# Transformer trunk: gated spatial mixing, banded attention, and two block-multiplied feed-forward layers

A Trainium2 kernel in Tile, and a series of changes to it. Each change is traced through the code, then its result is given.

The attention part runs 128 blocks `s`, eight key blocks for each of 16 heads: `score` handles one key block, and `value` follows `LAG = 2` blocks later. Around `value` every block takes `n` steps from the generator `fill`, which projects `q`, `k` and `v` of the next pair of heads in `heads()`. One pair is 144 steps, six `operand` halves of 24, and `stage` and `stage_v` copy finished operands into the places the heads read. Work given to `put_off` waits in `pending` until the modelled clock, which `tick` advances by 0.216 µs for a 512-column matmul, reaches its time. Waits between engines and DMAs are derived from the order in which Python traces the accesses, so a read traced before its write waits for nothing.

## The inputs

The reference program's inputs, by name, type and shape:

~~~text
x: float32 [1, 1024, 1024]
a_norm_g: float32 [1, 1024]
a_w_in: float32 [1, 1024, 2048]
a_v_norm_g: float32 [1, 1024]
a_w_s: float32 [1, 8, 128, 128]
a_b_s: float32 [1, 8, 128]
a_w_out: float32 [1, 1024, 1024]
kv_norm_g: float32 [1024]
w_kv: float32 [1024, 2048]
b_norm_g: float32 [1, 1024]
b_w_q: float32 [1, 1024, 1024]
b_rel_bias: float32 [1, 16, 257]
b_w_o: float32 [1, 1024, 1024]
f_norm_g: float32 [2, 1024]
f_w_in: float32 [2, 1024, 5632]
f_conv_w: float32 [2, 3, 5632]
f_conv_b: float32 [2, 5632]
f_w_down: float32 [2, 2816, 1024]
final_norm_g: float32 [1024]
~~~

## The kernel

This version passes the check below. Parts that the changes do not touch are left out, as marked.

~~~python
from contextlib import ExitStack
from itertools import cycle
import numpy as np
import concourse.bass as bass
import concourse.tile as tile
from concourse import mybir
from concourse._compat import with_exitstack
F32 = mybir.dt.float32
F32R = mybir.dt.float32r
AF = mybir.ActivationFunctionType
ALU = mybir.AluOpType
AX = mybir.AxisListType
PSUM = bass.MemoryType.PSUM
DRAM = bass.MemoryType.DRAM
P = 128
T = 1024
D = 1024
H = 512
KD = D // P
NB = T // P
FF = 2816
NF = FF // P
NP = NF // 2
NH = 16
START = 58
LAG = 2
EPS = 1e-6
NEG = -1e30
C_AG, C_VG, C_KVG, C_BG, C_FG = 0, 8, 16, 24, 32
C_CW = 48
C_CB = C_CW + 2 * 3 * 2 * NF
C_B256 = C_CB + 2 * 2 * NF
C_N = C_B256 + NH
def f32(ap):
    return ap.bitcast(F32)
@with_exitstack
def trunk(ctx: ExitStack, tc: tile.TileContext, x, a_win, a_wv, a_wst, a_bs, a_wout, w_kv, w_q, w_o,
          f_win, f_wdown, bias, cst, consts, fgain, out):
    nc = tc.nc
    V, S, G = nc.vector, nc.scalar, nc.gpsimd
# ... lines 41 to 43 left out
    def tick(n=H):
        clock[0] += max(n / 2400, 0.107) + 0.0025
        if inside[0]:
            return
        inside[0] = True
        while pending and pending[0][0] <= clock[0]:
            pending.pop(0)[2]()
        inside[0] = False
    def put_off(us, fn):
        pending.append((clock[0] + us, len(pending), fn))
        pending.sort(key=lambda e: e[0])
    def catch_up():
        while pending:
            pending.pop(0)[2]()
    cp = ctx.enter_context(tc.tile_pool(name="cp", bufs=1))
    yp = ctx.enter_context(tc.tile_pool(name="yp", bufs=16))
    wp = ctx.enter_context(tc.tile_pool(name="wp", bufs=4))
    dp = ctx.enter_context(tc.tile_pool(name="dp", bufs=1, space=DRAM))
    psum = {}
    def open_psum(n, bufs, small=4):
        psum["ctx"], psum["n"] = ExitStack(), n
        psum["a"] = psum["ctx"].enter_context(tc.tile_pool(name="pj", bufs=bufs, space=PSUM, reuse_waits="tile"))
        open_small(small)
    def open_small(bufs=4):
        psum["s"] = psum["ctx"].enter_context(tc.tile_pool(name="sm", bufs=bufs, space=PSUM, reuse_waits="tile"))
    raws = {}
    def open_raw(bufs):
        raws["ctx"] = ExitStack()
        raws["p"] = raws["ctx"].enter_context(tc.tile_pool(name="wr", bufs=bufs, reuse_waits="tile"))
    def new_raw(shape, name="raw"):
        return raws["p"].tile(shape, F32, tag="raw", name=name)
    def open_places():
        psum["ctx"], psum["turn"] = ExitStack(), ExitStack()
        psum["up"], psum["gate"] = [None] * 2, [None] * 2
        for i, ctx, side in ((0, "ctx", "right"), (1, "turn", "left")):
            pool = psum[ctx].enter_context(tc.tile_pool(name=f"pl{i}", bufs=1, space=PSUM, side=side, reuse_waits="tile"))
            for n in ("up", "gate"):
                psum[n][i] = pool.tile([P, T], F32, tag=n, name=n)
        psum["banks"] = cycle([psum["gate"][1][:, hs] for hs in halves])
    def close_psum():
        psum["ctx"].close()
    def psA(name):
        return psum["a"].tile([P, psum["n"]], F32, tag="ps", name=name)
    def psS(name):
        if "banks" in psum:
            return next(psum["banks"])
        return psum["s"].tile([P, H], F32, tag="ps", name=name)
    cc = cp.tile([P, C_N], F32, name="cc")
    ident = cp.tile([P, P], F32, name="ident")
    ones = cp.tile([P, P], F32, name="ones")
    mhalf = cp.tile([P, NB], F32, name="mhalf")
    nc.sync.dma_start(ident, consts[:, 0:P])
    nc.scalar.dma_start(cc, cst)
    G.memset(ones, 1.0)
    G.memset(mhalf, -0.5)
    def col(c):
        return cc[:, c:c + 1]
    def split(hi, lo, src, eng=V):
        behind[S] = S.copy(hi, src)
        return eng.tensor_tensor(lo, src, f32(hi), op=ALU.subtract)
    class Halves:
        def __init__(self, tiles):
            self.tiles = [t.rearrange("p (k c) -> p k c", c=P) for t in tiles]
        def __getitem__(self, i):
            return self.tiles[i[1] // 4][i[0], i[1] % 4, i[2]]
    def new_w():
        return wp.tile([P, H], F32R, tag="whi", name="whi"), wp.tile([P, H], F32R, tag="wlo", name="wlo")
    def load_w(src, gain=None, pool=None, new=None, lo=None):
        raw = new_raw([P, KD, P])
        nc.sync.dma_start(raw, src)
        if gain is not None:
            with tc.issue_after(behind[G].ins):
                G.tensor_tensor(raw, raw, cc[:, gain:gain + KD].unsqueeze(2).broadcast_to([P, KD, P]), op=ALU.mult)
        if pool:
            w = tuple(pool.tile([P, T], F32R, tag=n, name=n).rearrange("p (k c) -> p k c", c=P) for n in ("whi", "wlo"))
# ... lines 119 to 121 left out
        for i in range(2):
            split(*ws[i], raw.rearrange("p k c -> p (k c)")[:, halves[i]], lo if lo and i else V)
        return tuple(Halves(t) for t in zip(*ws))
    def proj(ps, w, xs):
        for _ in products(ps, w, xs, range(KD), KD - 1):
            pass
    def products(ps, w, xs, ks, last):
        wh, wl = w
# ... lines 130 to 144 left out
    def rstd_of(sums, n, pool):
        v = pool.tile([P, NB], F32, tag="st", name="st")
        r = pool.tile([P, NB], F32, tag="st", name="st")
        behind["mean"] = V.tensor_scalar(v[:, :n], sums, 1.0 / D, EPS, op0=ALU.mult, op1=ALU.add)
        behind[G] = G.tensor_tensor(r[:, :n], v[:, :n], mhalf[:, :n], op=ALU.pow)
        return r
    def spread(r, pool):
        dg = pool.tile([P, 4, P], F32, tag="f", name="dg")
        V.tensor_tensor(dg, ident.unsqueeze(1).broadcast_to([P, 4, P]),
                        r[:, 0:4].unsqueeze(2).broadcast_to([P, 4, P]), op=ALU.mult)
        bc = psS("bc")
        nc.tensor.matmul(bc, ones, dg.rearrange("p a b -> p (a b)"), start=True, stop=True)
        return bc
    accs = [2]
    def square_sum(acc, h, m, pool, cs=slice(0, H), apart=False):
        if m < 2:
            acc.append(pool.tile([P, H], F32, tag="acc", name="acc", bufs=accs[0]))
            S.activation(acc[m], h, AF.Square)
            return
        sq = pool.tile([P, H], F32, tag="f", name="sq")
# ... lines 165 to 183 left out
    def new_y():
        return yp.tile([P, H], F32R, tag="yh", name="yh"), yp.tile([P, H], F32R, tag="yl", name="yl")
    def norm_tile(h, bc, k, gain, pool):
        y = pool.tile([P, H], F32, tag="f", name="y")
# ... lines 188 to 197 left out
        def __init__(self, parts):
            self.parts = parts
        def __getitem__(self, i):
            t = i[1].start // H
            return self.parts[t][i[0], i[1].start - t * H:i[1].stop - t * H]
    def new_h(pool):
        q = {jt: pool.tile([P, 4, H], F32, name="h%d%d" % jt) for jt in ((0, 1), (1, 0), (1, 1), (0, 0))}
        return q, [Row([q[k // 4, t][:, k % 4, :] for t in range(2)]) for k in range(KD)]
    def norm(h, acc, t, gain, ys):
        def scale(r):
            bc = spread(r, npl)
            def tile_k(k):
                ys[t][k] = norm_tile(h[k][:, halves[t]], bc, k, gain, npl)
            for k in range(KD):
                put_off(0.9 * k, lambda k=k: tile_k(k))
        put_off(8.5, lambda: rstd_rows(acc, npl, lambda r: put_off(2.9 if t else 6.0, lambda: scale(r))))
    LEFT = {1: "A11", 2: "A12", 3: "S4", 4: "A22", 5: "S1", 6: "S2", 7: "S3"}
    RIGHT = {1: "B11", 2: "B21", 3: "B22", 4: "T4", 5: "T1", 6: "T2", 7: "T3"}
    tpool, late = {}, []
    def new_x():
        return {n: [None] * 4 for n in ("B12", *RIGHT.values())}
    def new_t():
        return tuple(tpool["p"].tile([P, H], F32R, tag=n, name=n) for n in ("th", "tl"))
# ... lines 221 to 223 left out
            def tile_k(k):
                y = h[k][:, halves[0]]
                V.scalar_tensor_tensor(y, y, col(gain + k), bc, op0=ALU.mult, op1=ALU.mult)
                X["B21" if k >= 4 else "B11"][k % 4] = b = new_y()
                split(*b, y, V if k % 2 else G)
# ... lines 229 to 234 left out
            def ys_of(k):
                return [[h[i][:, hs] for hs in halves] for i in (k, k + 4)]
            def part(n, k, new, y, eng=V):
                X[n][k] = b = new()
                split(*b, y, eng)
            def row(work, parts):
                for k, fn in enumerate(work):
                    fn(k)
                    if k:
                        parts(k - 1)
                parts(len(work) - 1)
            def scaled(k):
                y = h[k][:, halves[1]]
                V.scalar_tensor_tensor(y, y, col(gain + k), bc, op0=ALU.mult, op1=ALU.mult)
            def t1(k):
                (y11, y12), _ = ys_of(k)
                V.tensor_tensor(y11, y12, y11, op=ALU.subtract)
            def t2(k):
                (y11, y12), (y21, y22) = ys_of(k)
                V.tensor_tensor(y12, y22, y12, op=ALU.subtract)
                V.tensor_tensor(y22, y22, y11, op=ALU.subtract)
                G.tensor_tensor(y21, y21, y22, op=ALU.subtract)
# ... lines 257 to 276 left out
    def block_sum(A, n, new, eng):
        if n not in A:
            a, b, op = {"S1": ("A21", "A22", ALU.add), "S2": ("S1", "A11", ALU.subtract),
                        "S3": ("A11", "A21", ALU.subtract), "S4": ("A12", "S2", ALU.subtract)}[n]
            a, b = block_sum(A, a, new, eng), block_sum(A, b, new, eng)
            A[n] = new()
            eng.tensor_tensor(A[n], a, b, op=op)
        return A[n]
    h_ctx = ExitStack()
    hp = h_ctx.enter_context(tc.tile_pool(name="hp", bufs=1, side="right", reuse_waits="tile"))
    npool_ctx = ExitStack()
    npl = npool_ctx.enter_context(tc.tile_pool(name="npl", bufs=3, side="right", reuse_waits="tile"))
    h_all, h = new_h(hp)
    hsave = [dp.tile([KD, P, T], F32, name=f"hsave{i}") for i in range(3)]
    open_psum(H, 4)
    open_raw(3)
    X = new_x()
    with tc.tile_pool(name="a1", bufs=1, reuse_waits="tile") as a1, \
            tc.tile_pool(name="a2", bufs=2, reuse_waits="tile") as a2, \
            tc.tile_pool(name="a8", bufs=8, reuse_waits="tile") as a8:
        ws = a1.tile([P, KD, 2 * P], F32R, name="ws")
        bsb = a1.tile([P, KD, P], F32, name="bsb")
        def load_x(t):
            st = a2.tile([P, 4], F32, tag="xst", name="xst")
            st2 = a2.tile([P, 4, 2], F32, tag="xst2", name="xst2")
            xs = [[a8.tile([P, H], F32, tag="x", name="xt") for j in range(2)] for i in range(4)]
            def load(i, j):
                return nc.sync.dma_start(xs[i][j], x[t * H + i * P:t * H + (i + 1) * P, halves[j]])
            def transpose(k, ps):
                for i in range(4):
                    nc.tensor.transpose(ps[:, i * P:(i + 1) * P], xs[i][k // 4][:, (k % 4) * P:(k % 4 + 1) * P], ident)
                    tick(0)
                (V.tensor_copy if k % 2 else S.copy)(h[k][:, halves[t]], ps)
            def transpose_block(i, j, ps, copy):
                for k in range(4):
                    nc.tensor.transpose(ps[:, k * P:(k + 1) * P], xs[i][j][:, k * P:(k + 1) * P], ident)
                    tick(0)
                copy(h_all[j, t][:, :, i * P:(i + 1) * P], ps.rearrange("p (k c) -> p k c", c=P))
# ... lines 315 to 322 left out
            def stats():
                for i in range(4):
                    for j in range(2):
                        junk = npl.tile([P, H], F32, tag="f", name="sq")
                        S.activation(junk, xs[i][j], AF.Square, accum_out=st2[:, i, j:j + 1])
                V.tensor_reduce(st, st2, axis=AX.X, op=ALU.add)
                return rstd_of(st, 4, npl)
            return load, transpose, transpose_block, part, stats
        def first_rstd(r):
            rb = a2.tile([P, H], F32, tag="rb", name="rb")
            S.copy(rb, spread(r, npl))
            return rb
        class Columns:
            def __init__(self, c):
                self.cs, self.w, self.raw = halves[c], [None] * KD, {}
            def load(self, k, raw=None):
                raw = new_raw([P, 2, H]) if raw is None else raw
                nc.sync.dma_start(raw, a_wv[k * P:(k + 2) * P, self.cs].rearrange("(j p) c -> p j c", p=P))
                self.raw[k], self.raw[k + 1] = raw[:, 0, :], raw[:, 1, :]
            def split(self, k, w=None):
                self.w[k] = w or new_y()
                split(*self.w[k], self.raw[k])
            def early(self, k):
                self.load(k)
                for j in range(2):
                    self.split(k + j, new_w())
# ... lines 349 to 356 left out
        def gate(t, r, rb, cols, between):
            vst = a2.tile([P, 4, 2], F32, tag="vst", name="vst")
            vms = a2.tile([P, 4], F32, tag="vms", name="vms")
            vs, vr = [None] * 2, []
            for c in range(2):
                vs[c] = a2.tile([P, 4, H], F32, tag="v", name="v")
                for n in range(4):
# ... lines 364 to 377 left out
                    junk = npl.tile([P, H], F32, tag="f", name="sq")
# ... lines 379 to 382 left out
            def spatial(g, u):
                vn = npl.tile([P, H], F32, tag="f", name="vn")
                G.tensor_tensor(vn.rearrange("p (n c) -> p n c", c=P), vs[g // 4][:, :, g % 4 * P:(g % 4 + 1) * P],
                                vr[0][:, 0:4].unsqueeze(2).broadcast_to([P, 4, P]), op=ALU.mult)
                vh = a2.tile([P, H], F32R, tag="vh", name="vh")
                vl = a2.tile([P, H], F32R, tag="vl", name="vl")
                split(vh, vl, vn)
                put_off(1.5 + 1.5 * (g == 0), lambda: mix(g, u, vh, vl))
            def mix(g, u, vh, vl):
                s = a2.tile([P, H], F32, tag="s", name="s")
# ... lines 393 to 405 left out
                gh = yp.tile([P, H], F32R, tag="yh", name="gh")
                gl = yp.tile([P, H], F32R, tag="yl", name="gl")
                split(gh, gl, s, G)
                gs[g] = (gh, gl)
            for g in range(KD):
# ... lines 411 to 413 left out
                u = a2.tile([P, H], F32, tag="u", name="u")
                V.tensor_tensor(u, ps, rb[0], op=ALU.mult)
                S.activation(u, u, AF.Gelu_apprx_tanh)
                put_off(5.0 if g == 0 else 0, lambda g=g, u=u: spatial(g, u))
            return gs
        def out_a(t, gs, room=None):
            hs = halves[t]
            acc = []
            for m in range(KD):
                w = load_w(a_wout[m])
                ps = (psS if m == KD - 1 and room else psA)("ops")
                if m == KD - 1 and room:
                    room()
                if m == 0 or m == KD - 1 and room:
                    by_tile(ps, lambda k: tuple(a[:, k, :] for a in w), lambda k: gs[k])
                else:
                    proj(ps, w, gs)
                V.tensor_tensor(h[m][:, hs], ps, h[m][:, hs], op=ALU.add)
                nc.sync.dma_start(hsave[0][m, :, hs], h[m][:, hs])
                square_sum(acc, h[m][:, hs], m, npl)
            return acc
# ... lines 435 to 438 left out
        with tc.manual_schedule(engines={mybir.EngineType.Activation, mybir.EngineType.DVE}):
# ... lines 440 to 450 left out
            for k in (2, 4, 6):
                cols[0].load(k, None if k < 6 else a2.tile([P, 4, H], F32, tag="v", name="raw")[:, 0:2, :])
# ... lines 453 to 457 left out
        def load_ws():
            wsf = new_raw([P, KD, P], "wsf")
            nc.sync.dma_start(wsf, a_wst)
            with tc.issue_after(loaded.ins):
                nc.sync.dma_start(bsb, a_bs.partition_broadcast(P))
            G.memset(wsf[64:P, :, 0:64], 0.0)
            split(ws[:, :, 0:P], ws[:, :, P:], wsf)
        def rest(c, n):
            if c == n == 0:
                def block(i):
# ... lines 468 to 471 left out
                    if i == 3:
                        with tc.issue_after(hi.ins):
                            rs.append(stats())
                for i in range(1, 4):
                    put_off(1.5 * i, lambda i=i: block(i))
            if (c, n) == (1, 0):
                load_ws()
            if (c, n) == (1, 1):
                rb0.append(first_rstd(rs[0]))
        gs = gate(0, lambda: rs[0], rb0, cols, rest)
        load, transpose, _, part, stats = load_x(1)
        for j in range(2):
            for i in range(4):
                load(i, j)
        catch_up()
        rs.append(stats())
        for k in range(KD):
            put_off(2.0 * k, lambda k=k: (transpose(k, psS("xT")), part(k)))
        put_off(16, lambda: rb1.append(first_rstd(rs[1])))
        cols = [Columns(c) for c in range(2)]
        def room():
            cols[0].early(0)
            for k in (2, 4, 6):
                cols[0].load(k)
                for j in range(2):
                    put_off(0.65 * (k + j - 1), lambda k=k + j: cols[0].split(k))
        acc = out_a(0, gs, room)
        catch_up()
        gs = gate(1, lambda: rs[1], rb1, cols, lambda c, n: None)
        catch_up()
        norm_first(h, acc, C_FG, X)
        acc = out_a(1, gs)
# ... lines 504 to 506 left out
    def ffn(l, X):
        gs = {n: dp.tile([P, NP, H], F32, name=f"g{n}{l}") for n in RIGHT.values()}
        ds = {f"S{i}": dp.tile([P, NP, H], F32, name=f"dS{i}{l}") for i in range(1, 5)}
# ... lines 510 to 512 left out
        tpool["p"] = left.enter_context(tc.tile_pool(name=f"tp{l}", bufs=12, reuse_waits="tile"))
        f = {"a": left.enter_context(tc.tile_pool(name=f"fa{l}", bufs=4, reuse_waits="tile"))}
        right = ExitStack()
        rings = {n: cycle([h_all[jt][:, k:k + w, :].rearrange("p k c -> p (k c)") for k in range(0, 4, w)])
                 for n, jt, w in (("s", (0, 0), 1), ("t", (1, 1), 1), ("ds", (1, 0), 1), ("d", (0, 1), 2))}
        def open_right():
            catch_up()
            npool_ctx.close()
            f["S"] = right.enter_context(tc.tile_pool(name=f"fS{l}", bufs=4, side="right", reuse_waits="tile"))
# ... lines 522 to 527 left out
        for j in range(3, NF):
            steps += [(j - (p == 4), p, None) for p in (1, 4, 5, 6, 2, 7, 3)]
        steps.append((NF - 1, 4, None))
        blocks, ready, due = {}, [], []
        state = [{"ps": [psum[n][j % 2] for n in ("up", "gate")], "a": [None, None]} for j in range(NF)]
        def load(j):
            raw = [new_raw([P, KD, P]) for _ in range(2)]
            for i in range(2):
                behind["load"] = nc.sync.dma_start(raw[i], f_win[l, i * NF + j])
            flat = [r.rearrange("p k c -> p (k c)") for r in raw]
            blocks[j] = {f"A{i + 1}{k + 1}": flat[i][:, halves[k]] for i in range(2) for k in range(2)}
        def make():
            n = len(ready)
            j, p, x = steps[n]
            if n in shared:
                ready.append(ready[shared[n]])
                return
            if j not in blocks:
                load(j)
                if j > 2 and j % 2:
                    due.append(j // 2 - 1)
                if j == NF - 1:
                    due.append(j // 2)
            src = block_sum(blocks[j], p if x else LEFT[p], lambda: f["S"].tile([P, H], F32, tag="S", name="S"), V)
            w = new_w()
            split(*w, src)
            ready.append(w)
        def keep(ps):
            s = next(rings["s"])
            behind["s"] = S.copy(s, ps)
            return s
        def conv(j, part):
            src, c = state[j]["ps"][part], part * NF + j
            cw = C_CW + (l * 3) * 2 * NF + c
            state[j]["a"][part] = a = f["a"].tile([P, T], F32, tag="a", name="a")
# ... lines 563 to 566 left out
        def gated(j):
# ... lines 568 to 574 left out
            B = {"B11": b11, "B21": b21, "B22": b22}
# ... lines 576 to 578 left out
            for n, b in B.items():
                nc.sync.dma_start(gs[n][:, q, :], b)
        def down_sums(q):
            rows = [next(rings["d"]) for _ in range(2)]
            with tc.issue_after(behind["load"].ins):
                for i in range(2):
                    nc.sync.dma_start(rows[i], f_wdown[l, (2 * q + i) * P:(2 * q + i + 1) * P, :])
            A = {f"A{n + 1}{k + 1}": rows[k][:, halves[n]] for n in range(2) for k in range(2)}
            for n in ds:
                nc.sync.dma_start(ds[n][:, q, :], block_sum(A, n, lambda: next(rings["ds"]), G))
        for n, (j, p, x) in enumerate(steps):
            if n == plain - 3:
                open_right()
            while len(ready) < min(n + 4, len(steps)) and (len(ready) <= plain or n >= plain - 3):
                make()
            st = state[j]
# ... lines 595 to 606 left out
            ready[n] = True
            while due and not late:
                down_sums(due.pop(0))
            (u1, u2), (g1, g2) = ([ps[:, hs] for hs in halves] for ps in st["ps"])
            product({1: u1, 2: u1, 3: u2, 4: g1, 5: u2, 6: g2, 7: g2}[p], w, X[RIGHT[p]], p in (1, 5))
# ... lines 612 to 615 left out
            elif p == 6:
                st["s2"] = keep(g2)
            if late and p in (1, 5, 6):
                with tc.issue_after(behind["s"].ins):
                    for _ in range(2):
# ... lines 621 to 633 left out
    def down(l, gs, ds, hold, after):
        wd = f_wdown[l].rearrange("(q e p) c -> p q e c", e=2, p=P)
        with tc.tile_pool(name=f"dx{l}", bufs=4, reuse_waits="tile") as dx, \
                tc.tile_pool(name=f"du{l}", bufs=2, side="right", reuse_waits="tile") as du, ExitStack() as entry:
# ... lines 638 to 640 left out
            ready, raw, sets = [], {}, [0]
            end = 4 if l else 1
            def load(p, q):
                n = min(2, NP - q)
                g, d = (dx.tile([P, 2, H], F32, tag="raw", name="raw") if (sets[0] % 4 >= 2) != (sets[0] >= 20) else new_raw([P, 2, H])
                        for _ in range(2))
                sets[0] += 1
                src = {1: wd[:, q:q + n, 0, halves[0]], 2: wd[:, q:q + n, 1, halves[0]],
                       4: wd[:, q:q + n, 1, halves[1]]}
                with tc.issue_after(behind["down"].ins) if sets[0] > 1 else ExitStack():
                    nc.sync.dma_start(d[:, :n, :], src[p] if p in src else ds[LEFT[p]][:, q:q + n, :])
                    behind["down"] = nc.sync.dma_start(g[:, :n, :], gs[RIGHT[p]][:, q:q + n, :])
                for i in range(n):
                    raw[p, q + i] = d[:, i, :], g[:, i, :]
            def make():
# ... lines 656 to 660 left out
                if l and len(ready) == len(steps) - 1:
                    w = tuple(du.tile([P, H], F32R, tag=n, name=n, bufs=1) for n in ("wlh", "wll"))
                w = w or new_w()
                for parts, src in ((w, d), (x, g)):
# ... lines 665 to 667 left out
                    order[S] = behind[S]
                ready.append((w, x))
            order = {}
            s1, acc = [None] * 4, [[], []]
            def whole(p, m, ps, cs=slice(0, H), sums=None):
                (h11, h12), (h21, h22) = ([h[i][:, hs] for hs in halves] for i in (m, m + 4))
                if p == 1:
                    s1[m] = du.tile([P, H], F32, tag="s1", name="s1", bufs=4)
                    S.copy(s1[m], ps)
                    return
                if p in (6, 7):
                    u = du.tile([P, H], F32, tag="u", name="u")
# ... lines 680 to 689 left out
            for n, (p, q) in enumerate(steps):
                while len(ready) < min(n + 4, len(steps)):
                    make()
                if n in range(8, 24, 2):
                    k = n // 2 - 4
                    for hs in halves:
                        nc.sync.dma_start(h[k][:, hs], hold[k, :, hs])
                if n == 24:
                    entry.close()
                b = "a" if p in (1, 2, 5, 3) else "b"
                if n > len(steps) - end:
                    continue
                def tiles(m, todo, cs=slice(0, H)):
                    ps, ms = bank[b][m], slice(m * P, (m + 1) * P)
                    for k in todo:
# ... lines 705 to 733 left out
    def open_h(l):
        nonlocal h_ctx, h_all, h
        h_ctx = ExitStack()
        hp = h_ctx.enter_context(tc.tile_pool(name="hb", bufs=1, side="right", reuse_waits="tile"))
        h_all, h = new_h(hp)
        open_n(l)
    def open_n(l):
        nonlocal npool_ctx, npl
        npool_ctx = ExitStack()
        npl = npool_ctx.enter_context(tc.tile_pool(name=f"nd{l}", bufs=3, side="right", reuse_waits="tile"))
# ... lines 744 to 750 left out
    osave = dp.tile([2, KD, P, T], F32, name="osave")
    rows = [(slice(0, 64), slice(64, P)), (slice(64, P), slice(0, 64))]
    def weights(p, what, pool=None):
        return load_w(w_q[p] if what == "q" else w_kv[p + (KD if what == "v" else 0)],
                      C_BG if what == "q" else C_KVG, pool)
    bt_ctx, b0_ctx = ExitStack(), ExitStack()
    bt = bt_ctx.enter_context(tc.tile_pool(name="bt", bufs=2, reuse_waits="tile"))
    b0 = b0_ctx.enter_context(tc.tile_pool(name="b0", bufs=1, reuse_waits="tile"))
    QE, QS, KM, KS = ([b0.tile([P, T], F32R, name=f"{n}0")] for n in ("qe", "qs", "km", "ks"))
    def constant_rows(c, places):
        oth = rows[c][1]
        for tl, off in ((QE[c], P), (KM[c], P + T)):
            for hs in halves:
                e = places()
                nc.sync.dma_start(e[oth], consts[oth, off + hs.start:off + hs.stop])
                S.copy(tl[oth, hs], e[oth])
    parts = {}
    def operand(p, what, w, t):
        hs = halves[t]
        if t == 0:
            if what == "v":
                parts[p, what] = [b1.tile([P, NB, 64], F32R, tag=f"v{n}", name=f"v{n}") for n in ("hi", "lo")]
            else:
                parts[p, what] = [bt.tile([P, T], F32R, tag=f"t{n}", name=f"t{n}") for n in ("hi", "lo")]
# ... lines 775 to 786 left out
        else:
            vT = b2.tile([P, H], F32, tag="vT", name="vT")
            S.copy(vT, ps)
            put_off(1.2, lambda: transpose_v(vT, t, hi, lo))
    def stage(hd, cs=slice(0, T)):
        p, c = divmod(hd, 2)
        own, oth = rows[c]
        q, k = parts[p, "q"], parts[p, "k"]
        if cs.start == 0:
            G.memset(f32(QE[c][own.stop % P:own.stop % P + 1, :]), 0.0)
        for dst, src in ((KM[c][own], k[0]), (QE[c][own], q[0]), (QS[c][own], q[0]), (QS[c][oth], q[1]),
                         (KS[c][own], k[1]), (KS[c][oth], k[0])):
            nc.sync.dma_start(f32(dst[:, cs]), f32(src[own, cs]))
    def first(what, t):
        for _ in operand(0, what, None, t):
            pass
    wv_ctx = ExitStack()
    wv = wv_ctx.enter_context(tc.tile_pool(name="wv", bufs=1, reuse_waits="tile"))
# ... lines 805 to 809 left out
    constant_rows(0, lambda: wv.tile([P, H], F32, tag="e", name="e", bufs=4))
# ... lines 811 to 826 left out
    LAST = KD - 1
    os_ = [[None] * KD, [None] * KD]
    def psO(name):
        return psum["a"].tile([P, H], F32, tag="po", name=name)
    def psP(name):
        return psum["a"].tile([P, H], F32, tag="pr", name=name)
    def load_o(k, t):
        os_[t][k] = oh, ol = new_y()
        nc.sync.dma_start(f32(oh), osave[0, k, :, halves[t]])
        behind["o"] = nc.sync.dma_start(f32(ol), osave[1, k, :, halves[t]])
    hr = []
    with tc.tile_pool(name="b1", bufs=1, reuse_waits="tile") as b1, \
            tc.tile_pool(name="b2", bufs=2, reuse_waits="tile") as b2, \
            tc.tile_pool(name="b3", bufs=3, reuse_waits="tile") as b3:
        for place, n in ((QE, "qe"), (QS, "qs"), (KM, "km"), (KS, "ks")):
            place.append(b1.tile([P, T], F32R, name=f"{n}1"))
        VH, VL = ([b1.tile([P, NB, P], F32R, name=f"{n}{c}") for c in range(2)] for n in ("vh", "vl"))
        constant_rows(1, lambda: b2.tile([P, H], F32, tag="o", name="e"))
# ... lines 845 to 848 left out
        def heads():
            order = [(p, what) for p in range(1, KD) for what in ("q", "k", "v")]
            w = weights(*order[0])
            for n, (p, what) in enumerate(order):
                nw = weights(*order[n + 1]) if n + 1 < len(order) else None
                for t in range(2):
                    yield from operand(p, what, w, t)
                w = nw
        def transpose_v(vT, t, hi, lo):
# ... lines 858 to 866 left out
        def stage_v(p):
            for dst, src in zip((VH[1], VL[1]), parts[p, "v"]):
                nc.sync.dma_start(f32(dst[:, :, 64:P]), f32(src))
        class Max:
            def __init__(self, hd):
                self.hd, self.c = hd, hd % 2
                self.bt = b2.tile([P, 512], F32, tag="bias", name="bias")
                nc.sync.dma_start(self.bt, bias[hd])
                self.ma = b2.tile([P, NB], F32, tag="ma", name="ma")
                self.mb = b2.tile([P, NB], F32, tag="mb", name="mb")
            def block(self, b):
# ... lines 878 to 884 left out
                junk = b1.tile([P, 2 * P], F32, tag="junk", name="junk")
# ... lines 886 to 892 left out
                if b == NB - 1:
                    V.scalar_tensor_tensor(mb[:, 2:], ma[:, 2:], col(C_B256 + self.hd), mb[:, 2:], op0=ALU.add, op1=ALU.max)
            def row(self):
                row = 64 if self.c == 0 else 0
                ps = psS("mr")
                nc.tensor.transpose(ps[0:NB, 0:P], self.mb, ident)
                tick(0)
                mr = b2.tile([NB, P], F32R, tag="mr", name="mr")
                S.copy(mr, ps[0:NB, 0:P])
                nc.sync.dma_start(f32(QE[self.c][row:row + 1, :]), f32(mr))
        marks = [None] * 3
        class Head:
            def __init__(self, hd, bt, done):
                self.hd, self.c, self.bt, self.done = hd, hd % 2, bt, done
                self.po = [None, None]
                self.p = {}
            def score(self, kb):
                c, bt = self.c, self.bt
                nq = min(5, NB - kb)
                n2 = min(2, nq)
                ks = slice(kb * P, (kb + 1) * P)
                q0 = kb * P
                pf = b3.tile([P, 5 * P], F32, tag="p", name="p")
                n2 *= P
                n = nq * P
                def product(a, b):
                    ps = psS("st")[:, :b - a]
                    cols = slice(q0 + a, q0 + b)
                    nc.tensor.matmul(ps, KM[c][:, ks], QE[c][:, cols], start=True, stop=False)
                    tick(b - a)
                    nc.tensor.matmul(ps, KS[c][:, ks], QS[c][:, cols], start=False, stop=True)
                    tick(b - a)
                    return ps
                near = product(0, n if nq <= 4 else n2)
                marks[0] = V.tensor_tensor(pf[:, :n2], near[:, :n2], bt[:, :n2], op=ALU.add)
                S.activation(pf[:, :n2], pf[:, :n2], AF.Exp)
                if nq > 2:
                    far = near[:, n2:] if nq <= 4 else product(n2, n)
                    S.activation(pf[:, n2:n], far, AF.Exp, bias=col(C_B256 + self.hd))
                ph = b3.tile([P, 5 * P], F32R, tag="ph", name="ph")
                pl = b3.tile([P, 5 * P], F32R, tag="pl", name="pl")
                marks[1] = S.copy(ph[:, :n], pf[:, :n])
                marks[2] = G.tensor_tensor(pl[:, :n], pf[:, :n], f32(ph[:, :n]), op=ALU.subtract)
                self.p[kb] = (ph, pl)
# ... lines 937 to 956 left out
        class Pair:
            def __init__(self, p):
                self.p = p
                self.o, self.den = [None, None], [None, None]
            def done(self, c, t, po):
                own, oth = rows[c]
                if c == 0:
                    self.o[t] = b2.tile([P, H], F32, tag="o", name="o")
                    self.den[t] = b2.tile([P, H], F32, tag="den", name="den")
# ... lines 966 to 969 left out
                o, den, p = self.o[t], self.den[t], self.p
                if p == LAST:
                    os_[t][p] = oh, ol = new_y()
                else:
                    oh, ol = (b1.tile([P, H], F32R, tag=n, name=n) for n in ("oh", "ol"))
                def piece(i):
                    cs = slice(i * P, (i + 1) * P)
                    with tc.issue_after(marks[0].ins):
                        V.reciprocal(den[:, cs], den[:, cs])
                    V.tensor_tensor(o[:, cs], o[:, cs], den[:, cs], op=ALU.mult)
                    if i == 3:
                        split(oh, ol, o)
                        if p < LAST:
                            nc.sync.dma_start(osave[0, p, :, halves[t]], f32(oh))
                            nc.sync.dma_start(osave[1, p, :, halves[t]], f32(ol))
                for i in range(4):
                    put_off(0 if p == LAST else (5.0 if t == 0 else 20.0 if p < LAST - 1 else 0.5) + 2.0 * i, lambda i=i: piece(i))
        for t in range(2):
            first("v", t)
        catch_up()
        close_psum()
        open_psum(H, 2)
        mx = Max(0)
        for b in range(NB):
            put_off(4.0 + 0.8 * b, lambda b=b: mx.block(b))
        put_off(11.2, mx.row)
        fill = heads()
        early = 0
        while pending or early < START:
            next(fill)
            early += 1
        def output(todo):
            for m, load, bank in todo:
                w = load()
                ps = bank("wo")
                yield from products(ps, w, os_[0], range(LAST), None)
                outs.append((m, w, ps))
        outs, head, waiting, ws = [], None, [], {}
        loads = [0, 2, 8, 10, 11, 12]
        mid, end = {2: (0,), 3: (2,), 4: (4,), 5: (6,)}, {2: (1,), 3: (3,), 4: (5,), 5: (7,)}
        for s in range(NH * NB):
            hd, i = divmod(s, NB)
            p, c = divmod(hd, 2)
            if i == 0:
                if c == 0:
                    pair = Pair(p)
                head = Head(hd, mx.bt, pair.done)
                mx = None
            n = 11 if s % 16 < 9 else 7
            if s % 16 == 9:
                n = 144 - 9 * 11 - 6 * 7
            if p == 0:
                n = (144 - early) * (s + 1) // 16 - (144 - early) * s // 16
            if p == LAST:
                if c == i == 0:
                    for _ in fill:
                        pass
                    catch_up()
                n = 5
                if c == 0 and i == LAG:
                    for k in range(LAST):
                        load_o(k, 0)
                    todo = [(m, lambda m=m: ws.pop(m), psP if m < 2 else psS) for m in range(6)]
                    fill = output(todo[:3])
                if s - LAST * 2 * NB in loads:
                    m = loads.index(s - LAST * 2 * NB)
                    with ExitStack() as after:
                        for ins in marks:
                            after.enter_context(tc.issue_after(ins.ins))
                        ws[m] = load_w(w_o[m]) if m < 2 else load_w(w_o[m], new=new_y, lo=G)
            if s == NH * NB - 6:
                for i2 in range(4):
                    place = f32(bt.tile([P, T], F32R, tag=("thi", "tlo")[i2 % 2], name="hr"))
                    for j in range(2):
                        hr.append(place[:, halves[j]])
                        with tc.issue_after(behind["o"].ins):
                            nc.sync.dma_start(hr[-1], hsave[1][2 * i2 + j, :, halves[0]])
            head.score(i)
            waiting.append((head, i))
            if i == c and hd + 1 < NH:
                stage(hd + 1)
            if i == LAG and c == 0:
                stage_v(p)
            for _ in range(n // 2):
                next(fill, None)
            if hd + 1 < NH:
                if i == 1:
                    mx = Max(hd + 1)
                for b in mid.get(i, ()):
                    mx.block(b)
                if i == 6:
                    put_off(0.5, mx.row)
            if len(waiting) > LAG:
                h0, b = waiting.pop(0)
                h0.value(b)
            for _ in range(n - n // 2):
                next(fill, None)
            if mx:
                for b in end.get(i, ()):
                    mx.block(b)
        for _ in fill:
            pass
        fill = output(todo[3:])
        for h0, b in waiting:
            for _ in range(14):
                next(fill)
            h0.value(b)
        for _ in fill:
            pass
        catch_up()
    b0_ctx.close()
    open_h("b")
    X = new_x()
    with tc.tile_pool(name="wo", bufs=KD - 2, reuse_waits="tile") as wop:
        ws = [w for _, w, _ in outs] + [load_w(w_o[m], pool=wop) for m in range(6, KD)]
        for t in range(2):
            acc = []
            for m in range(KD):
                if t == 0 and m < len(outs):
                    ps = outs[m][2]
                    for _ in products(ps, ws[m], os_[0], [LAST], LAST):
                        pass
                    if m == 5:
                        for k in range(LAST):
                            load_o(k, 1)
                        ws[2:6] = [load_w(w_o[i], pool=wop, lo=G) for i in range(2, 6)]
                        for k in range(KD):
                            nc.sync.dma_start(h[k][:, halves[1]], hsave[1][k, :, halves[1]])
                else:
                    ps = psP("wo")
                    proj(ps, ws[m], os_[t])
                V.tensor_tensor(h[m][:, halves[t]], ps, h[m][:, halves[1]] if t else hr[m], op=ALU.add)
                nc.sync.dma_start(hsave[2][m, :, halves[t]], h[m][:, halves[t]])
                square_sum(acc, h[m][:, halves[t]], m, npl)
            (norm_second if t else norm_first)(h, acc, C_FG + KD, X)
# ... lines 1105 to 1108 left out
    def back(n, i, j):
        ps = psS("fin")
        c0 = n * H + i * P
        for k in range(4):
            nc.tensor.transpose(ps[:, k * P:(k + 1) * P], h[4 * j + k][:, c0:c0 + P], ident)
            tick(0)
        return ps
    def store(n, i, j, o, queue=nc.sync):
        queue.dma_start(out[n * H + i * P:n * H + (i + 1) * P, halves[j]], o)
    def new_o():
        return yp.tile([P, H], F32, tag="yh", name="o")
    gained = []
    def final(n, acc, cs=slice(0, H)):
        if not fg:
            for j in range(2):
                fg.append(yp.tile([P, H], F32, tag="yl", name="fg"))
                nc.scalar.dma_start(fg[j], fgain[halves[j]].partition_broadcast(P))
        i0, blocks = cs.start // P, range(cs.start // P, cs.stop // P)
        def rows(r, i, j):
            ps, o = back(n, i, j), new_o()
            with tc.issue_after(behind["h"].ins):
                V.scalar_tensor_tensor(o, ps, r[:, i - i0:i - i0 + 1], fg[j], op0=ALU.mult, op1=ALU.mult)
            store(n, i, j, o)
        def gain(i):
            ps = back(1, i, 1)
            gained.append(new_o())
            V.tensor_tensor(gained[i], ps, fg[1], op=ALU.mult)
        def scaled(r):
            for i in blocks:
                S.mul(gained[i], gained[i], r[:, i - i0:i - i0 + 1])
                store(1, i, 1, gained[i], nc.scalar if i0 else nc.sync)
                put_off(4.0, lambda i=i: rows(r, i, 0))
        if n:
            put_off(1.6 if i0 else 2.6, lambda: rstd_rows(acc, npl, scaled, cs))
        else:
            put_off(8.5, lambda: rstd_rows(acc, npl, lambda r: [
                put_off(2.9 + 0.6 * i, lambda i=i: rows(r, i // 2, i % 2)) for i in range(8)]))
            for i in range(4):
                put_off(16.0 + 0.8 * i, lambda i=i: gain(i))
    gs, ds = ffn(1, X)
    open_n(1)
    down(1, gs, ds, hsave[2], final)
    catch_up()
    npool_ctx.close()
    h_ctx.close()
    close_psum()
def _pack(w):
    return w.reshape(KD, P, -1, P).transpose(2, 1, 0, 3)
def _cols(v):
    return v.reshape(-1, P).T
# ... lines 1159 to 1171 left out
def _bias(rb):
    i, j = np.arange(P)[:, None], np.arange(2 * P)[None, :]
    clip = lambda d: np.clip(d, -128, 128) + 128
    return np.concatenate([rb[:, clip(j - i)], rb[:, clip(i + P - j)]], axis=2)
def arrays_of(inputs):
    g = {k: np.asarray(v) for k, v in inputs.items()}
    cst = np.concatenate([
        _cols(g["a_norm_g"][0]), _cols(g["a_v_norm_g"][0]), _cols(g["kv_norm_g"]), _cols(g["b_norm_g"][0]),
        _cols(g["f_norm_g"].reshape(-1)), _cols(g["f_conv_w"].reshape(-1)), _cols(g["f_conv_b"].reshape(-1)),
        np.broadcast_to(g["b_rel_bias"][0][:, -1], (P, NH)),
    ], axis=1)
    return {
# ... lines 1184 to 1199 left out
def kernel(**inputs):
# ... lines 1201 to 1204 left out
    for name, a in arrays_of(inputs).items():
        a = np.ascontiguousarray(a)
        arrays[f"in_{name}"] = a
        args.append(nc.dram_tensor(f"in_{name}", a.shape, mybir.dt.from_np(a.dtype), kind="ExternalInput").ap())
    args.append(nc.dram_tensor("out_0", (T, D), F32, kind="ExternalOutput").ap())
# ... lines 1210 to 1214 left out
~~~

## The check

Each version is built for the chip and then run in the instruction-level simulator with its race detector on. The run must end, and the outputs must be finite and agree with the reference within bounds. A version can fail by a data race (a PSUM bank conflict among them), a semaphore race, a deadlock, NaN or inf, wrong values, a read of memory that it has not written, or a refusal by the build. The simulator fills memory that was never written with NaN and refuses most reads of bytes that still belong to an earlier tile. Tile gives a tile its slot at its first write; tiles of one tag take their slots in the order in which the code first writes them, while other ready work may be reordered; a deadlock over slots is found when the kernel is built.

## Change 1, to the kernel above

~~~diff
--- before.py
+++ after.py
@@ -1046,9 +1046,9 @@
                             nc.sync.dma_start(hr[-1], hsave[1][2 * i2 + j, :, halves[0]])
             head.score(i)
             waiting.append((head, i))
-            if i == c and hd + 1 < NH:
+            if i == 0 and hd + 1 < NH:
                 stage(hd + 1)
-            if i == LAG and c == 0:
+            if i == (LAG if p < LAST else 5) and c == 0:
                 stage_v(p)
             for _ in range(n // 2):
                 next(fill, None)
~~~

The change issues `stage(hd + 1)` at block 0 of every head instead of at block `c`, and moves `stage_v` of the last pair from block `LAG` to block 5. Two things are to be checked: whether `heads()` has traced both halves of the next pair's `q` and `k` in `parts` when an odd head calls `stage`, and whether `stage_v(LAST)` fills `VH[1]` and `VL[1]` before the odd head's `value` reads them.

Blocks with `s % 16 < 9` take `n = 11` steps, and `stage(hd + 1)` stands before its block's own steps. The order in `heads()` is `q`, `k`, `v`, two halves each, so the second half of `k` covers steps 73 to 96 and is copied out of PSUM after them. Head 3 at block 0 calls `stage(4)` after 8 * 11 = 88 steps of its pair. Pair 0 is not affected: with `early` at least 58, it has at least 58 + 43 = 101 steps there.

`stage_v(LAST)` in block 5 of head 14 writes `VH[1]` and `VL[1]`, after the drain of `fill`. Head 15 first reads them in `value(0)`, in its own block 2, so that place holds.

The first DMA of `stage(4)` reads all 1024 columns of `k[0]`, a `thi` tile. Tag `thi` has two slots, taken in turn by `q` and `k`, so `parts[2, "k"]` took the slot of `parts[1, "k"]` when its first half was written. Columns 512 to 1023 still belong to that earlier tile, and a chip would stage pair 1's keys.

Verdict: it reads memory that it has not written, or goes out of bounds.

Result: the version read memory that it had not written, or went out of bounds.

~~~text
RuntimeError: Attempt to read data for sbuf tensor thi_9439 (id: 1700) accessed memory that's potentially conflicting with
  - thi_8668 (line 774, id: 1575)
~~~

## Change 2, to the kernel above

~~~diff
--- before.py
+++ after.py
@@ -1,5 +1,5 @@
 from contextlib import ExitStack
-from itertools import cycle
+from itertools import chain, cycle
 import numpy as np
 import concourse.bass as bass
 import concourse.tile as tile
@@ -544,10 +544,10 @@
                 return
             if j not in blocks:
                 load(j)
-                if j > 2 and j % 2:
-                    due.append(j // 2 - 1)
+                if j > 2 and j % 2 == 0:
+                    due.append(j // 2 - 2)
                 if j == NF - 1:
-                    due.append(j // 2)
+                    due.extend((j // 2 - 1, j // 2))
             src = block_sum(blocks[j], p if x else LEFT[p], lambda: f["S"].tile([P, H], F32, tag="S", name="S"), V)
             w = new_w()
             split(*w, src)
@@ -980,10 +980,12 @@
                     if i == 3:
                         split(oh, ol, o)
                         if p < LAST:
-                            nc.sync.dma_start(osave[0, p, :, halves[t]], f32(oh))
-                            nc.sync.dma_start(osave[1, p, :, halves[t]], f32(ol))
+                            put_off(2.5 if p < LAST - 1 else 0, store)
+                def store():
+                    nc.sync.dma_start(osave[0, p, :, halves[t]], f32(oh))
+                    nc.sync.dma_start(osave[1, p, :, halves[t]], f32(ol))
                 for i in range(4):
-                    put_off(0 if p == LAST else (5.0 if t == 0 else 20.0 if p < LAST - 1 else 0.5) + 2.0 * i, lambda i=i: piece(i))
+                    put_off(0 if p == LAST else (5.0 if t == 0 else 22.0 if p < LAST - 1 else 0.5) + (1.2 if t else 2.0) * i, lambda i=i: piece(i))
         for t in range(2):
             first("v", t)
         catch_up()
@@ -1018,19 +1020,17 @@
             n = 11 if s % 16 < 9 else 7
             if s % 16 == 9:
                 n = 144 - 9 * 11 - 6 * 7
+            if p == LAST - 1 and s % 16 > 8:
+                n = 3 if i > 1 else n - 2
             if p == 0:
                 n = (144 - early) * (s + 1) // 16 - (144 - early) * s // 16
             if p == LAST:
+                n = 4 if c else (10, 10, 4, 3, 3, 3, 10, 10)[i]
                 if c == i == 0:
-                    for _ in fill:
-                        pass
-                    catch_up()
-                n = 5
-                if c == 0 and i == LAG:
                     for k in range(LAST):
                         load_o(k, 0)
                     todo = [(m, lambda m=m: ws.pop(m), psP if m < 2 else psS) for m in range(6)]
-                    fill = output(todo[:3])
+                    fill = chain(fill, output(todo[:3]))
                 if s - LAST * 2 * NB in loads:
                     m = loads.index(s - LAST * 2 * NB)
                     with ExitStack() as after:
@@ -1048,7 +1048,7 @@
             waiting.append((head, i))
             if i == c and hd + 1 < NH:
                 stage(hd + 1)
-            if i == LAG and c == 0:
+            if i == (LAG if p < LAST else 5) and c == 0:
                 stage_v(p)
             for _ in range(n // 2):
                 next(fill, None)
~~~

The change delays `down_sums` and the `osave` stores, respaces the fill, removes the drain before the last pair, chains `output` after `heads()`, and moves `load_o` to block 0 and the last `stage_v` to block 5. Two things are to be checked: whether `store` has written `osave` for pair `LAST - 1`, first half, before `load_o` reads it, and whether `parts[LAST, "v"]` is complete at `stage_v`.

Query blocks 0 to 3 need key blocks 0 to 3, and `value` trails by two blocks, so the first half of pair 6 closes with `value(3)` in block 5 of head 13, `s = 109`. Its `piece(3)` is due 5.0 + 2.0 * 3 = 11.0 µs later and only then queues `store`. `load_o(k, 0)` stands at the top of `s = 112`, with no `catch_up()` before it. Between them lie 2 + 3 + 3 fill steps, 1.73 µs, and the scores of blocks 6 and 7, 0.44 µs. The rest of `value(3)`, `value(4)`, `value(5)`, `mx.block(7)` and `mx.row` would have to spend 8.8 µs, some forty 512-column matmuls.

So `load_o(6, 0)` is traced while `store` is unborn. Nothing earlier writes that half of `osave[0, 6]`; the DMA has no write to wait for and fetches 128 x 512 elements that were never written.

At `stage_v(LAST)` the loop has taken 118 + 30 = 148 steps, past the 145th, which copies the last half of `v`. The `osave` read comes five blocks before it.

Verdict: it produces NaN or inf.

Result: the version produced NaN or inf.

~~~text
NonfiniteError: osave_8146 has 65536 nan elements, 100%
~~~

## Change 3, to the kernel above

~~~diff
--- before.py
+++ after.py
@@ -1,5 +1,5 @@
 from contextlib import ExitStack
-from itertools import cycle
+from itertools import chain, cycle
 import numpy as np
 import concourse.bass as bass
 import concourse.tile as tile
@@ -544,10 +544,10 @@
                 return
             if j not in blocks:
                 load(j)
-                if j > 2 and j % 2:
-                    due.append(j // 2 - 1)
+                if j > 2 and j % 2 == 0:
+                    due.append(j // 2 - 2)
                 if j == NF - 1:
-                    due.append(j // 2)
+                    due.extend((j // 2 - 1, j // 2))
             src = block_sum(blocks[j], p if x else LEFT[p], lambda: f["S"].tile([P, H], F32, tag="S", name="S"), V)
             w = new_w()
             split(*w, src)
@@ -980,10 +980,12 @@
                     if i == 3:
                         split(oh, ol, o)
                         if p < LAST:
-                            nc.sync.dma_start(osave[0, p, :, halves[t]], f32(oh))
-                            nc.sync.dma_start(osave[1, p, :, halves[t]], f32(ol))
+                            put_off(2.5 if p < LAST - 1 else 0, store)
+                def store():
+                    nc.sync.dma_start(osave[0, p, :, halves[t]], f32(oh))
+                    nc.sync.dma_start(osave[1, p, :, halves[t]], f32(ol))
                 for i in range(4):
-                    put_off(0 if p == LAST else (5.0 if t == 0 else 20.0 if p < LAST - 1 else 0.5) + 2.0 * i, lambda i=i: piece(i))
+                    put_off(0 if p == LAST else ((5.0, 22.0) if p < LAST - 1 else (2.0, 0.5))[t] + (1.2 if t else 2.0) * i, lambda i=i: piece(i))
         for t in range(2):
             first("v", t)
         catch_up()
@@ -1006,7 +1008,7 @@
                 outs.append((m, w, ps))
         outs, head, waiting, ws = [], None, [], {}
         loads = [0, 2, 8, 10, 11, 12]
-        mid, end = {2: (0,), 3: (2,), 4: (4,), 5: (6,)}, {2: (1,), 3: (3,), 4: (5,), 5: (7,)}
+        mid, end = {2: (1,), 3: (3,), 4: (5,), 5: (7,)}, {1: (0,), 2: (2,), 3: (4,), 4: (6,)}
         for s in range(NH * NB):
             hd, i = divmod(s, NB)
             p, c = divmod(hd, 2)
@@ -1015,22 +1017,18 @@
                     pair = Pair(p)
                 head = Head(hd, mx.bt, pair.done)
                 mx = None
-            n = 11 if s % 16 < 9 else 7
-            if s % 16 == 9:
-                n = 144 - 9 * 11 - 6 * 7
+            n = (6 if c else 12) + (1 - 2 * c if i == 0 else 0)
+            if p == LAST - 1 and c:
+                n = 6 if i < 4 else 3
             if p == 0:
                 n = (144 - early) * (s + 1) // 16 - (144 - early) * s // 16
             if p == LAST:
-                if c == i == 0:
-                    for _ in fill:
-                        pass
-                    catch_up()
                 n = 5
-                if c == 0 and i == LAG:
+                if c == 0 and i == LAG + 1:
                     for k in range(LAST):
                         load_o(k, 0)
                     todo = [(m, lambda m=m: ws.pop(m), psP if m < 2 else psS) for m in range(6)]
-                    fill = output(todo[:3])
+                    fill = chain(fill, output(todo[:3]))
                 if s - LAST * 2 * NB in loads:
                     m = loads.index(s - LAST * 2 * NB)
                     with ExitStack() as after:
@@ -1046,9 +1044,9 @@
                             nc.sync.dma_start(hr[-1], hsave[1][2 * i2 + j, :, halves[0]])
             head.score(i)
             waiting.append((head, i))
-            if i == c and hd + 1 < NH:
+            if i == 0 and hd + 1 < NH:
                 stage(hd + 1)
-            if i == LAG and c == 0:
+            if i == (LAG if p < LAST else 5) and c == 0:
                 stage_v(p)
             for _ in range(n // 2):
                 next(fill, None)
~~~

The change defers the `osave` stores and `down_sums`, respaces the fill and `Max` blocks, removes the last pair's drain, and shifts `stage`, `stage_v` and `load_o`. Two things are to be checked: whether both halves of the next pair's `q` and `k` are traced when an odd head calls `stage` at block 0, and whether pair `LAST - 1` has stored its first half to `osave` before `load_o` reads it.

An even head of pairs 1 to 6 takes 13 + 7 * 12 = 97 steps. The second half of `k` yields its last step as number 96, and the next `next(fill, None)` resumes behind that yield and copies the half out. So at block 0 of an odd head all four `q` and `k` halves are traced. Pair 0 stands at 101 or more, since `early` is at least 58. The DMAs of `stage` wait for those copies.

`piece(3)` for the first half of pair 6 is due 2.0 + 6.0 = 8.0 µs after `value(3)` at `s = 109`; `store` follows with delay 0. `load_o` stands at the top of `s = 115`. Pair 6 takes 97 + 36 = 133 steps, so 8 + 11 fill steps tick, 4.10 µs; five scores add 2.07. Five `value` calls multiply both `ph` and `pl`, at least 1.84, and `row` adds 0.11: above 8.1 before three `mx.block` calls. The store is traced first.

The last half of `v` is copied in block 2 and `transpose_v` follows 1.2 µs later; blocks 3 and 4 tick ten fill steps, 2.16 µs, before `stage_v` in block 5.

Verdict: it passes the check.

Result: the version passed the check.

## Change 4, to the kernel above

~~~diff
--- before.py
+++ after.py
@@ -980,10 +980,12 @@
                     if i == 3:
                         split(oh, ol, o)
                         if p < LAST:
-                            nc.sync.dma_start(osave[0, p, :, halves[t]], f32(oh))
-                            nc.sync.dma_start(osave[1, p, :, halves[t]], f32(ol))
+                            put_off(2.5 if p < LAST - 1 else 0, store)
+                def store():
+                    nc.sync.dma_start(osave[0, p, :, halves[t]], f32(oh))
+                    nc.sync.dma_start(osave[1, p, :, halves[t]], f32(ol))
                 for i in range(4):
-                    put_off(0 if p == LAST else (5.0 if t == 0 else 20.0 if p < LAST - 1 else 0.5) + 2.0 * i, lambda i=i: piece(i))
+                    put_off(0 if p == LAST else (5.0 if t == 0 else 22.0 if p < LAST - 1 else 0.5) + (1.2 if t else 2.0) * i, lambda i=i: piece(i))
         for t in range(2):
             first("v", t)
         catch_up()
~~~

The change moves the two `osave` stores into a deferred `store` and alters the delays of the second half's `piece` calls. Two things are to be checked: whether each `store` reads `oh` and `ol` before a later `split` writes the next tiles into their single slots, and whether `osave` for pair `LAST - 1`, first half, is written before `load_o` reads it.

`oh` and `ol` have one slot each in `b1`, written by `split` in `piece(3)`. For pairs below 6 the first half splits at 11.0 µs and stores 2.5 µs later, at 13.5. The second half, which closes later still, splits 22.0 + 1.2 * 3 = 25.6 µs after its own `done` and stores at 28.1. That `done` falls in block 1 of the next pair; the next split belongs to that pair's first half, 11.0 µs after its block 13. Between those blocks lie 6 + 77 + 3 + 21 + 3 = 110 fill steps, 23.7 µs, so the split comes 34.7 µs or more after, or for pair 6 at the `catch_up()` of `s = 112`, which 18 more fill steps and 14 scores put more than 30 µs after. Every `store` is traced before its slot is written again.

For pair 6, `value(3)` runs at `s = 109`. At `s = 112` the `catch_up()` pops `piece(3)`, which appends `store` to `pending`; `while pending` tests again and pops that too. `load_o(k, 0)` follows at `s = 114`, in block `LAG`. Its DMAs therefore read `osave` behind a traced write and wait for it.

Verdict: it passes the check.

Result: the version passed the check.

## Change 5, on top of change 4

~~~diff
--- before.py
+++ after.py
@@ -1,5 +1,5 @@
 from contextlib import ExitStack
-from itertools import cycle
+from itertools import chain, cycle
 import numpy as np
 import concourse.bass as bass
 import concourse.tile as tile
@@ -544,10 +544,10 @@
                 return
             if j not in blocks:
                 load(j)
-                if j > 2 and j % 2:
-                    due.append(j // 2 - 1)
+                if j > 2 and j % 2 == 0:
+                    due.append(j // 2 - 2)
                 if j == NF - 1:
-                    due.append(j // 2)
+                    due.extend((j // 2 - 1, j // 2))
             src = block_sum(blocks[j], p if x else LEFT[p], lambda: f["S"].tile([P, H], F32, tag="S", name="S"), V)
             w = new_w()
             split(*w, src)
~~~

The change queues each `down_sums` entry when the next even `j` is loaded, queues the final two at `NF - 1`, and imports `chain`. Two things are to be checked: whether `due` receives every `q` below `NP` exactly once and is emptied before `down` reads `ds`, and whether the `rings["d"]` and `rings["ds"]` places in `h_all` are rewritten only after their earlier readers.

`load(j)` runs once for each `j`, under `if j not in blocks`. Even `j` from 4 to 20 append `j // 2 - 2`, which is 0 to 8; `j = 21` extends by 9 and 10. That is all eleven values below `NP`, once each. `make` reaches `(21, 1)` at least three steps ahead, and more steps of the list follow, each passing `while due and not late`. `late` has steps `p` of 1, 5 and 6 of every `j` from 2 on to shrink in, and the version before queued 9 and 10 at this same load. The writes of `ds` are thus traced inside `ffn`, before `down` loads them.

`rings["d"]` has two places and `rings["ds"]` four. One `down_sums` uses exactly two rows and the four sums `S1` to `S4`, so each call returns to the places of the call before. The new row DMAs are traced after the GpSimd reads of the old rows, and the new sums after the stores of the old ones; both get a wait. The row DMAs stand behind an `f_win` load, which needs a `raw` slot freed by `split` and `V`, never by these GpSimd sums, so no circle forms.

Verdict: it passes the check.

Result: the version passed the check.

## Change 6, on top of change 3

~~~diff
--- before.py
+++ after.py
@@ -1023,8 +1023,12 @@
             if p == 0:
                 n = (144 - early) * (s + 1) // 16 - (144 - early) * s // 16
             if p == LAST:
+                if c == i == 0:
+                    for _ in fill:
+                        pass
+                    catch_up()
                 n = 5
-                if c == 0 and i == LAG + 1:
+                if c == 0 and i == LAG:
                     for k in range(LAST):
                         load_o(k, 0)
                     todo = [(m, lambda m=m: ws.pop(m), psP if m < 2 else psS) for m in range(6)]
~~~

The change restores the drain of `fill` and the `catch_up()` at the start of the last pair, and moves `load_o` and the chained `output` from block `LAG + 1` to `LAG`. Two things are to be checked: whether the first half of `osave` is stored for every pair below `LAST` before `load_o` reads it, and whether each `ws[m]` is loaded before `output` pops it.

Pair 6 closes its first half with `value(3)` in block 5 of head 13, `s = 109`, which queues the four `piece` calls. At `s = 112` the loop runs `fill` to its end and then `catch_up()`. That empties `pending`, including the `store` that `piece(3)` appends while it is being emptied. First halves of lower pairs closed at least 16 blocks before and fall under the same call. `load_o(k, 0)` is traced at `s = 114`, so each of its DMAs finds a write of `osave` before it and waits for it.

`loads` places `ws[0]`, `ws[1]` and `ws[2]` at `s` = 112, 114 and 120. The chained `output` starts in block 2, at `s = 114`, and takes five steps per block; one `m` over `range(LAST)` is 7 * 3 = 21 steps. `ws[0]` is popped at step 1, `ws[1]` at step 22, in `s = 118`, and `ws[2]` at step 43, in `s = 122`. `ws[3]` to `ws[5]` load at `s` = 122 to 124, and `output(todo[3:])` begins after the loop. Every pop finds its key.

Verdict: it passes the check.

Result: the version passed the check.

## Change 7, on top of change 3

~~~diff
--- before.py
+++ after.py
@@ -1044,9 +1044,9 @@
                             nc.sync.dma_start(hr[-1], hsave[1][2 * i2 + j, :, halves[0]])
             head.score(i)
             waiting.append((head, i))
-            if i == 0 and hd + 1 < NH:
+            if i == c and hd + 1 < NH:
                 stage(hd + 1)
-            if i == (LAG if p < LAST else 5) and c == 0:
+            if i == LAG and c == 0:
                 stage_v(p)
             for _ in range(n // 2):
                 next(fill, None)
~~~

The change puts `stage(hd + 1)` back at block `c` and `stage_v(p)` back at block `LAG` for every pair, keeping the undrained fill. Two things are to be checked: whether `heads()` and `transpose_v` have written all of `parts[LAST, "v"]` when `stage_v(LAST)` reads it, and whether `stage` of an even head precedes the `mx.block(0)` that reads its operands.

In pair 6 the even head takes 13 + 7 * 12 = 97 steps and the odd head 4 * 6 + 4 * 3 = 36, together 133 of 144. Blocks 0 and 1 of head 14 add 5 each, which makes 143. `stage_v(LAST)` now stands in block 2, behind `score(2)` and before that block's own steps. The second half of `v` yields its last step as number 144; `S.copy(vT, ps)` runs on the 145th `next`, and `transpose_v` 1.2 µs of clock after that. Neither has been traced.

`stage` for an even head is called by the odd head before it, in block 1, after at least 97 + 5 = 102 steps. `mx.block(0)` comes from `end` at the bottom of that same block, so this place holds.

`stage_v` reads the whole of `vhi` and `vlo`. Each tag has one slot in `b1`, and `parts[LAST, "v"]` took it from pair 6 when its first half was written. The bytes of the second half, key blocks 4 to 7, still belong to pair 6's tiles. The DMAs read them there; a chip would give head 15 the wrong values.

Verdict: it reads memory that it has not written, or goes out of bounds.

Result: the version read memory that it had not written, or went out of bounds.

~~~text
RuntimeError: Attempt to read data for sbuf tensor vlo_12924 (id: 2234) accessed memory that's potentially conflicting with
  - vlo_12268 (line 772, id: 2136)
~~~

## Change 8, on top of change 3

~~~diff
--- before.py
+++ after.py
@@ -1017,7 +1017,7 @@
                     pair = Pair(p)
                 head = Head(hd, mx.bt, pair.done)
                 mx = None
-            n = (6 if c else 12) + (1 - 2 * c if i == 0 else 0)
+            n = 12 if c == 0 else 6
             if p == LAST - 1 and c:
                 n = 6 if i < 4 else 3
             if p == 0:
~~~

The change gives each block of an even head 12 fill steps and each block of an odd head 6, dropping the one-step adjustment at block 0. Two things are to be checked: whether the second half of the next pair's `k` has been written to `parts` when `stage` reads it at block 0 of an odd head, and whether `parts[p, "v"]` is complete at each `stage_v(p)`.

In pairs 1 to 6 the even head takes 8 * 12 = 96 steps before block 0 of the odd head, where `stage(hd + 1)` stands in front of that block's own steps. The halves of `q` and `k` are 4 * 24 = 96 steps. The 96th `next` returns at the last yield of the second half of `k`; the copy out of PSUM stands behind that yield and runs only when the generator is resumed by the 97th. Pair 0 has its own formula and stands at 101 or more, so head 3 is the first to meet this.

At `s = 24` `stage(4)` therefore reads `k[0]`, a `thi` tile, with columns 512 to 1023 unwritten. The tag has two slots, and `parts[2, "k"]` holds the one of `parts[1, "k"]`. Its first half has replaced 512 columns; the others still belong to the earlier tile and are read as such. On a chip head 4 would score against stale keys.

For pairs 1 to 6 the last half of `parts[p, "v"]` is copied on the first `next` of its own pair, and 24 steps pass before `stage_v(p)` in block 2; pair 6 falls short by 12, made up in blocks 0 to 2 of the last pair. That place comes later and holds.

Verdict: it reads memory that it has not written, or goes out of bounds.

Result: the version read memory that it had not written, or went out of bounds.

~~~text
RuntimeError: Attempt to read data for sbuf tensor thi_9446 (id: 1701) accessed memory that's potentially conflicting with
  - thi_8668 (line 774, id: 1575)
~~~

## Change 9, on top of change 5

~~~diff
--- before.py
+++ after.py
@@ -1020,19 +1020,17 @@
             n = 11 if s % 16 < 9 else 7
             if s % 16 == 9:
                 n = 144 - 9 * 11 - 6 * 7
+            if p == LAST - 1 and s % 16 > 8:
+                n = 3 if i > 1 else n - 2
             if p == 0:
                 n = (144 - early) * (s + 1) // 16 - (144 - early) * s // 16
             if p == LAST:
-                if c == i == 0:
-                    for _ in fill:
-                        pass
-                    catch_up()
                 n = 5
-                if c == 0 and i == LAG:
+                if c == 0 and i == LAG + 1:
                     for k in range(LAST):
                         load_o(k, 0)
                     todo = [(m, lambda m=m: ws.pop(m), psP if m < 2 else psS) for m in range(6)]
-                    fill = output(todo[:3])
+                    fill = chain(fill, output(todo[:3]))
                 if s - LAST * 2 * NB in loads:
                     m = loads.index(s - LAST * 2 * NB)
                     with ExitStack() as after:
@@ -1050,7 +1048,7 @@
             waiting.append((head, i))
             if i == c and hd + 1 < NH:
                 stage(hd + 1)
-            if i == LAG and c == 0:
+            if i == (LAG if p < LAST else 5) and c == 0:
                 stage_v(p)
             for _ in range(n // 2):
                 next(fill, None)
~~~

The change reduces the fill late in pair `LAST - 1`, removes the drain before the last pair, chains `output` after `heads()`, and moves `load_o` to block `LAG + 1` and the last `stage_v` to block 5. Two things are to be checked: whether pair `LAST - 1` has stored its first half to `osave` before `load_o` reads it, and whether `parts[LAST, "v"]` is fully written when `stage_v(LAST)` reads it.

`piece(3)` of pair 6's first half is due 11.0 µs after `value(3)` at `s = 109`, and `load_o` stands at the top of `s = 115`. This place rests on the clock: 23 fill steps and five scores tick 7.0 µs of it, and the `value` and `mx.block` calls between add theirs. With that order granted, the second place still decides, since it is a matter of counting alone.

Pair 6 takes 9 * 11 = 99 steps, then 1 in block 1 of head 13 and 6 * 3 = 18 after it: 118 of 144. No drain follows. Blocks 0 to 4 of head 14 add 5 each, so `stage_v(LAST)`, in front of block 5's own steps, comes after 143. The second half of `v` is copied on the 145th `next`, and `transpose_v` is put off 1.2 µs beyond that.

`stage_v` reads all of `vhi` and `vlo`, tags with one slot each. `parts[LAST, "v"]` took the slots when its first half was written; key blocks 4 to 7 still belong to pair 6's tiles. The first DMA, from `vhi`, reads those bytes, and a chip would stage old values for head 15.

Verdict: it reads memory that it has not written, or goes out of bounds.

Result: the version read memory that it had not written, or went out of bounds.

~~~text
RuntimeError: Attempt to read data for sbuf tensor vhi_12944 (id: 2236) accessed memory that's potentially conflicting with
  - vhi_12288 (line 772, id: 2138)
~~~
